# A change to a kernel

A Trainium2 kernel in Tile. Each change is traced through the code before it is run; then its result is given, and at the end why.

## The inputs

From the reference program:

~~~python
D_MODEL = 1024
BATCH = 1
SEQ = 512
DEPTH = 1
DN_HEADS = 8
DN_HEAD_DIM = 64
DN_WIDTH = DN_HEADS * DN_HEAD_DIM
DN_CONV = 3
DN_CHUNK = 64
ATT_GROUPS = ((128, 1), (512, 4), (2048, 16))
N_GROUPS = 3
ATT_HEADS_PER_GROUP = 8
ATT_HEAD_DIM = 64
ATT_HEADS = N_GROUPS * ATT_HEADS_PER_GROUP
ATT_WIDTH = ATT_HEADS * ATT_HEAD_DIM
ATT_OUT_WIDTH = ATT_HEADS_PER_GROUP * ATT_HEAD_DIM
ATT_BLOCK = 64
ALIBI_MAX = 8.0
D_FF = 2816
FFN_CONV = 3
IN_PROJ_SIZES = (3 * DN_WIDTH, DN_WIDTH, 2 * DN_HEADS, 2 * DN_HEADS,
                 ATT_WIDTH, ATT_WIDTH, ATT_WIDTH, D_MODEL, D_MODEL)
D_IN_PROJ = 3 * DN_WIDTH + DN_WIDTH + 4 * DN_HEADS + 3 * ATT_WIDTH + 2 * D_MODEL
EPS = 1e-6
NEG_INF = -1e30
kernel_name = "hybrid_deltanet_dilated_attn_convffn_block"
_drawn_inputs = setup_inputs
def setup_inputs(seed: int = 0) -> dict:
    key = jax.random.key(seed)
    ks = jax.random.split(key, 17)
    f32 = jnp.float32
    normal = lambda k, shape, scale: jax.random.normal(k, shape, f32) * scale
    dt = jnp.exp(jax.random.uniform(ks[5], (DEPTH, 2, DN_HEADS), f32, np.log(1e-3), np.log(1e-1)))
    return {
        "x": normal(ks[0], (BATCH, SEQ, D_MODEL), 1.0),
        "norm1_w": 1.0 + normal(ks[1], (DEPTH, D_MODEL), 0.05),
        "w_in": normal(ks[2], (DEPTH, D_MODEL, D_IN_PROJ), D_MODEL ** -0.5),
        "dn_conv_w": normal(ks[3], (DEPTH, DN_CONV, 3 * DN_WIDTH), DN_CONV ** -0.5),
        "dn_a_log": jnp.log(jax.random.uniform(ks[4], (DEPTH, 2, DN_HEADS), f32, 1.0, 16.0)),
        "dn_dt_bias": dt + jnp.log(-jnp.expm1(-dt)),
        "dn_out_norm_w": 1.0 + normal(ks[6], (DEPTH, DN_HEAD_DIM), 0.05),
        "attn_q_norm_w": 1.0 + normal(ks[7], (DEPTH, ATT_HEAD_DIM), 0.05),
        "attn_k_norm_w": 1.0 + normal(ks[8], (DEPTH, ATT_HEAD_DIM), 0.05),
        "w_dn_out": normal(ks[9], (DEPTH, DN_WIDTH, D_MODEL), DN_WIDTH ** -0.5),
        "w_attn_out": normal(ks[10], (DEPTH, ATT_OUT_WIDTH, D_MODEL), ATT_OUT_WIDTH ** -0.5),
        "w_o": normal(ks[11], (DEPTH, D_MODEL, D_MODEL), D_MODEL ** -0.5),
        "norm2_w": 1.0 + normal(ks[12], (DEPTH, D_MODEL), 0.05),
        "w_ffn_up": normal(ks[13], (DEPTH, D_MODEL, 2 * D_FF), D_MODEL ** -0.5),
        "ffn_conv_w": normal(ks[14], (DEPTH, FFN_CONV, 2 * D_FF), FFN_CONV ** -0.5),
        "w_ffn_down": normal(ks[15], (DEPTH, D_FF, D_MODEL), D_FF ** -0.5),
    }
def setup_inputs(seed=0):
    import zlib
    import numpy as np
    out = dict(_drawn_inputs(seed))
    spreads = {}
    factors = {'dn_out_norm_w': 2.862, 'attn_q_norm_w': 8.0, 'attn_k_norm_w': 8.0}
    for name, (base, spread) in spreads.items():
        noise = np.random.default_rng([zlib.crc32(name.encode()), seed]).standard_normal(out[name].shape)
        drawn = base * np.exp(spread * noise) if base else spread * noise
        out[name] = __import__('jax').numpy.asarray(drawn.astype(out[name].dtype))
    for name, factor in factors.items():
        out[name] = (out[name] * factor).astype(out[name].dtype)
    return out
~~~

## The kernel

This version passes the check below. Parts that the changes do not touch are left out, as marked.

~~~python
from contextlib import ExitStack
import numpy as np
import concourse.bass as bass
import concourse.bacc as bacc
import concourse.tile as tile
from concourse import mybir
from concourse.bass_utils import run_bass_kernel_spmd
F32 = mybir.dt.float32
F32R = mybir.dt.float32r
I32 = mybir.dt.int32
AF = mybir.ActivationFunctionType
ALU = mybir.AluOpType
AX = mybir.AxisListType
PSUM = bass.MemoryType.PSUM
DRAM = bass.MemoryType.DRAM
D = 1024
T = 512
KD = 8
EPS = 1e-6
NF = 22
BIG = -1e34
SLOPES = [float(np.float32(2.0) ** np.float32(-8.0 * (i + 1) / 24)) for i in range(24)]
V_N1, V_N2, V_CW, V_FCW = 0, 8, 16, 52
V_WQ, V_WK, V_ONW, V_DT, V_AL, V_END = 184, 185, 186, 187, 203, 219
C_ID, C_BO, C_CUM, C_QKM, C_END = 0, 128, 256, 512, 640
C_G0, C_G1, C_G2, C_AEND = 0, 768, 896, 1024
UNITS = [(0, p) for p in range(4)] + [(g, p) for p in range(4) for g in (1, 2)]
GATES = [(n, d) for n in ("GA", "GB") for d in range(8)]
LAST = 5
SEQ = ([("K", 0), ("Q", 0), ("Q", 1), ("Q", 2), ("U", 0), ("Q", 3)] + [("V", i) for i in range(4)]
       + [("Z", 0), ("U", 1), ("Z", 1), ("Z", 2), ("U", 2), ("Z", 3), GATES[0], ("U", 3)]
       + [("GP", 1), ("U", 4), ("U", 5)] + [x for i in range(6, 11) for x in (GATES[i - 3], ("U", i))] + [("U", 11)]
       + GATES[8:]
       + [(n, d) for n in ("YA", "YB") for d in range(8)] + [("WO", d) for d in range(8)])
LOAD, HOP, TRIP, LATE, SOON, EARLY = 4.5, 3.0, 8.0, 1.7, 0.9, 0.6
PACE = 1.0
TAIL, WARM = 2, 11
NBLK = {"K": 8, "Q": 2, "V": 2, "U": 8, "Z": 2, "YB": 1, "GB": 2, "GP": 4, "YA": 1, "GA": 2, "WO": 2}
WIDTH = {"U": 384, ("U", 0): 416}
class Stream:
    def __init__(self, drv, nc, pool, src, widths, ahead, bufs, tag, on_pool=()):
        self.drv, self.nc, self.pool, self.src, self.widths, self.ahead = drv, nc, pool, src, widths, ahead
        self.on_pool = on_pool
        self.bufs, self.tag = bufs, tag
        self.parts, self.loaded = [], []
        self.at = 0
    def load(self, upto):
        while len(self.loaded) < min(upto, len(self.widths)):
            b = len(self.loaded)
            w, wmax = self.widths[b], self.src.shape[2]
            st = self.pool.tile([128, wmax], F32, name="wst", tag="st" + self.tag, bufs=3)
            self.nc.sync.dma_start(st[:, :w], self.src[b, :, :w])
            self.loaded.append(st)
    def fetch(self, upto):
        nc = self.nc
        while len(self.parts) < min(upto, len(self.widths)):
# ... lines 57 to 61 left out
            hi = self.pool.tile([128, wmax], F32R, name="whi", tag="hi" + self.tag, bufs=self.bufs)
            lo = self.pool.tile([128, wmax], F32R, name="wlo", tag="lo" + self.tag, bufs=self.bufs)
# ... lines 64 to 67 left out
    def block(self, ahead=None):
        self.fetch(self.at + 1 + (self.ahead if ahead is None else ahead))
        r = self.parts[self.at]
        self.parts[self.at] = None
        self.at += 1
        return r
class Tiles:
    def __init__(self, stream, per):
        self.s, self.per, self.i, self.cur = stream, per, 0, None
    def next(self):
        if self.i % self.per == 0:
            self.cur = self.s.block()
        j = (self.i % self.per) * 128
        self.i += 1
        return self.cur[0][:, j:j + 128], self.cur[1][:, j:j + 128]
class Slots:
    def __init__(self, n):
        self.t = [0.0] * n
    def ready(self, k, now):
        return len(self.t) >= k and sorted(self.t)[k - 1] <= now
    def take(self, k):
        self.t = sorted(self.t)[k:]
class Driver:
    def __init__(self, nc):
        self.nc = nc
        self.now, self.chains = 0.0, []
        self.ready = self.end = 0.0
        self.free = {"V": 0.0, "S": 0.0, "G": 0.0}
    def reset(self):
        self.now = self.ready = self.end = 0.0
        self.free = {"V": 0.0, "S": 0.0, "G": 0.0}
    def charge(self, e, us):
        t = max(self.free[e], self.ready) + us
        self.free[e] = t
        self.end = max(self.end, t)
    def V(self, n, k=1):
        self.charge("V", k * max(0.28, 0.08 + n * 1.2e-3))
        return self.nc.vector
    def S(self, n, k=1):
        self.charge("S", k * (0.2 + n * 0.83e-3))
        return self.nc.scalar
    def G(self, n):
        self.charge("G", 0.15 + n * 2.2e-3)
        return self.nc.gpsimd
    def pe(self, us):
        self.now += us
        self.ready = max(self.ready, self.now) + 0.2
        self.end = max(self.end, self.ready)
    def add(self, gen, delay=0.0):
        c = [gen, self.now + delay, True, None]
        self.chains.append(c)
        return c
    def step(self, c):
        self.ready = self.end = max(self.now, c[1])
        r = next(c[0], False)
        if r is False:
            c[2] = False
            self.chains.remove(c)
        else:
            end = max(self.end, self.now)
            late = LATE if r == "pe" else SOON if r == "soon" else None
            c[1], c[3] = (end + (r or 0.0), None) if late is None else (end + late, end + EARLY)
        self.ready = self.end = self.now
    def due(self, ahead=0.3):
        batch = False
        while True:
            d = [c for c in self.chains if c[1] <= self.now + ahead or batch and c[3] and c[3] <= self.now]
            if not d:
                return
            c = min(d, key=lambda c: c[1])
            batch = batch or c[3] is not None
            self.step(c)
    def dense(self, cost):
        self.now += cost
        self.ready = self.end = self.now
        self.due()
    def next(self):
        d = min(self.chains, key=lambda c: c[1])
        self.now = max(self.now, d[1])
        self.step(d)
    def until(self, done):
        while not done():
            self.next()
    def finish(self, c):
        self.until(lambda: not c[2])
    def room(self, slots, k=1, spare=0):
        while not slots.ready(k + spare, self.now + 0.3):
            yield 0.3
        slots.take(k)
    def need(self, slots, k=1):
        while not slots.ready(k, self.now + 0.3):
            if len(slots.t) >= k:
                self.now = max(self.now, min(sorted(slots.t)[k - 1], min([c[1] for c in self.chains], default=1e9)))
                self.due(0.0)
            else:
                self.next()
        slots.take(k)
    def give(self, slots, k=1):
        slots.t += [self.end] * k
def hybrid(tc, A, out):
    nc = tc.nc
    ctx = ExitStack()
    def pool(stack, name, side=None, **kw):
        kw.setdefault("reuse_waits", "tile")
        if side:
            kw["side"] = side
        return stack.enter_context(tc.tile_pool(name=name, bufs=1, **kw))
    ctx.enter_context(tc.manual_schedule())
    drv = Driver(nc)
    V, S, G, pe = drv.V, drv.S, drv.G, drv.pe
    cp = pool(ctx, "cp")
    tp = pool(ctx, "tp")
    pd = ctx.enter_context(tc.tile_pool(name="pd", bufs=4, space=PSUM))
    pg = ctx.enter_context(tc.tile_pool(name="pg", bufs=4, space=PSUM))
    dr = ctx.enter_context(tc.tile_pool(name="dr", bufs=1, space=DRAM))
    wp = pool(ctx, "wp")
    n1ctx = ExitStack()
    def dense_ps():
        return pd.tile([128, 512], F32, name="dps", tag="d")
    def small_ps():
        return pg.tile([128, 512], F32, name="gps", tag="g")
    T2, PG, PD = Slots(6), Slots(4), Slots(4)
    def t2(name):
        return tp.tile([128, T], F32, name=name, tag="t2", bufs=6)
    def split(hi, lo, x):
        S(512).activation(hi, x, AF.Copy)
        V(512).tensor_tensor(lo, x, hi.bitcast(F32), ALU.subtract)
    def newton(y, x, tmp, scale, bias):
        n = x.shape[-1]
        V(n).tensor_scalar(x, x, scale, bias, op0=ALU.mult, op1=ALU.add)
        V(n).tensor_scalar(y.bitcast(I32), x.bitcast(I32), -0.5, float(0x5f3759df), op0=ALU.mult, op1=ALU.add)
        for _ in range(3):
            V(n).tensor_mul(tmp, x, y)
            V(n).scalar_tensor_tensor(tmp, tmp, -0.5, y, op0=ALU.mult, op1=ALU.mult)
            V(n).scalar_tensor_tensor(y, tmp, 1.5, y, op0=ALU.add, op1=ALU.mult)
    vec = cp.tile([128, V_END], F32, name="vec")
    con = cp.tile([128, C_END], F32, name="con")
    ident = con[:, C_ID:C_ID + 128]
    nc.sync.dma_start(vec, A["vec"])
    ones = cp.tile([128, 128], F32, name="ones")
    nc.gpsimd.memset(ones, 1.0)
    ws = Stream(drv, nc, wp, A["wa"], [WIDTH.get(x, WIDTH.get(x[0], 512)) for x in SEQ for _ in range(NBLK[x[0]])], 3, 5, "a",
                {b for b, n in enumerate(n for n, _ in SEQ for _ in range(NBLK[n])) if n in ("U", "Q", "V", "Z", "GA", "GB", "GP")})
    wt = Tiles(ws, 4)
    hh, hl = [None] * KD, [None] * KD
    flags = {}
    def parts(k, n):
        hh[k] = cp.tile([128, T], F32R, name="h" + n, tag=f"hh{k}")
        hl[k] = cp.tile([128, T], F32R, name="l" + n, tag=f"hl{k}")
    def hidden(k, xk):
        parts(k, "h")
        w = vec[:, V_N1 + k:V_N1 + k + 1]
        nc.scalar.activation(hh[k], xk, AF.Copy, scale=w)
        nc.vector.scalar_tensor_tensor(hl[k], xk, w, hh[k].bitcast(F32), op0=ALU.mult, op1=ALU.subtract)
    used = []
    def by_classes():
        xr = []
        for k in range(KD):
            while len(xr) < min(k + 2, KD):
                yield from drv.room(T2)
                xr.append(t2("xk"))
                nc.sync.dma_start(xr[-1], A["xt"][:, len(xr) - 1, :])
            while k not in used:
                yield 0.3
            drv.add(by_class(k, xr[k]), -2.0)
    def by_class(k, xk):
        w = vec[:, V_N1 + k:V_N1 + k + 1]
        V(512).scalar_tensor_tensor(xk, xk, w, rstd_[0], op0=ALU.mult, op1=ALU.mult)
        yield -2.0
        parts(k, "r")
        xo = xk.rearrange("p (j r) -> p r j", r=4)
        ho, lo = (a.rearrange("p (r j) -> p r j", r=4) for a in (hh[k], hl[k]))
        S(1024).activation(ho, xo, AF.Copy)
        yield -2.0
        V(900).tensor_tensor(lo, xo, ho.bitcast(F32), ALU.subtract)
        drv.give(T2)
        flags["class", k] = True
        if k == 2:
            flags["rewrite"] = True
        if k == KD - 1:
            del flags["rewrite"]
    acc = cp.tile([128, T], F32, name="acc", tag="rstd")
    def mm3(ps, wh, wl, xh, xl, first, last):
        nc.tensor.matmul(ps, wh, xh, start=first, stop=False)
        nc.tensor.matmul(ps, wh, xl, start=False, stop=False)
        nc.tensor.matmul(ps, wl, xh, start=False, stop=last)
    kps = [dense_ps() for _ in range(4)]
    warm = small_ps()
    for _ in range(WARM):
        nc.tensor.matmul(warm[:, 0:128], ones, ones, start=True, stop=True)
    xs = []
    def load_x(upto):
        while len(xs) < min(upto, KD):
            xs.append(t2("xk"))
            nc.sync.dma_start(xs[-1], A["xt"][:, len(xs) - 1, :])
    load_x(1)
    ws.load(1)
    load_x(2)
    for k in range(KD):
        xk = xs[k]
        ws.fetch(min(k + 2, 8))
        load_x(k + 3)
# ... lines 270 to 284 left out
    rtok = cp.tile([128, 2, 4], F32, name="rtok")
    rtmp = cp.tile([128, 2, 4], F32, name="rtmp")
    rstd_ = []
    def rownorm():
# ... lines 289 to 302 left out
        rstd_.append(cp.tile([128, T], F32, name="rstd", tag="rstd"))
# ... lines 304 to 306 left out
    wqk = cp.tile([128, 1], F32, name="wqk")
    nc.vector.scalar_tensor_tensor(wqk, vec[:, V_WQ:V_WQ + 1], 0.125, vec[:, V_WK:V_WK + 1],
                                   op0=ALU.mult, op1=ALU.mult)
    onwh = cp.tile([128, 1], F32, name="onwh")
# ... lines 311 to 314 left out
    kq = nb.tile([128, 4, 4, 2, 2, 64], F32, name="kq", tag="a")
    cx = nb.tile([128, 2, 4, 8, 64], F32, name="cx", tag="b")
    kt = nb.tile([128, 4, 512], F32, name="kt", tag="c")
    sm = n1.tile([128, 13, 64], F32, name="sm")
    egd = n1.tile([128, 2, 4, 2, 4], F32, name="egd")
    na = n1.tile([128, 2, 8], F32, name="na")
    def cm_dense(rhs_h, rhs_l, n, ps=None):
        if ps is None:
            drv.need(PD)
            ps = dense_ps()
        for k in range(n):
            wh, wl = wt.next()
            mm3(ps, wh, wl, rhs_h(k), rhs_l(k), k == 0, k == n - 1)
            drv.dense(0.695)
        return ps
    def h_dense(ps=None):
        return cm_dense(lambda k: hh[k], lambda k: hl[k], KD, ps)
    def pair_dense():
        drv.need(PD, 2)
        ps = [dense_ps(), dense_ps()]
        for k0 in (0, 4):
            for i in range(2):
                wh, wl = ws.block()
                for k in range(k0, k0 + 4):
                    drv.until(lambda: ("class", k) in flags)
                    c = slice((k - k0) * 128, (k - k0) * 128 + 128)
                    mm3(ps[i], wh[:, c], wl[:, c], hh[k], hl[k], k == 0, k == KD - 1)
                    drv.dense(0.695)
        return ps
    def conv(src, w0, scale_bc):
        w = [vec[:, w0 + i:w0 + i + 1] for i in range(3)]
        pre = t2("pre")
        V(512).tensor_tensor(pre, src, scale_bc, ALU.mult)
        yield pre
        y = t2("cy")
        S(512).activation(y, pre, AF.Copy, scale=w[1])
        yield y
        V(512).scalar_tensor_tensor(y[:, 1:], pre[:, :-1], w[0], y[:, 1:], op0=ALU.mult, op1=ALU.add)
        V(512).scalar_tensor_tensor(y[:, :-1], pre[:, 1:], w[2], y[:, :-1], op0=ALU.mult, op1=ALU.add)
        yield y
    def begin(gen):
        c = drv.add(gen)
        drv.step(c)
    done = {"Q": 0, "K": 0, "V": 0}
    def qkv_tile(n, m, dst, ps, slots):
        while not rstd_:
            yield 0.3
        yield from drv.room(T2, 1, 2)
        tiles = []
# ... lines 364 to 372 left out
        S(512).activation(th, y, AF.Tanh, scale=0.5)
# ... lines 374 to 380 left out
    DIAG = ((0, 0), (1, 1), (0, 1), (1, 0))
    HALF = [slice(0, 64), slice(64, 128)]
# ... lines 383 to 390 left out
    pre0 = n1.tile([128, 2048], F32, name="pre0", tag="tmp")
    ab = pre0[:, 0:128].rearrange("p (s c) -> p s c", s=4)
    def decays():
        row = lambda i: pre0[:, T + i * 64:T + i * 64 + 64]
# ... lines 395 to 399 left out
        for f in range(2):
            for hf in range(2):
                d = f ^ hf
                P = HALF[hf]
# ... lines 404 to 412 left out
        V(64).tensor_scalar(z, u, 2.0, None, op0=ALU.add)
# ... lines 414 to 419 left out
        V(64).scalar_tensor_tensor(sp, sp, 2.0, z, op0=ALU.add, op1=ALU.mult)
        V(64).scalar_tensor_tensor(sp, x, 0.0, sp, op0=ALU.max, op1=ALU.add)
# ... lines 422 to 450 left out
        pt = small_ps()
# ... lines 452 to 456 left out
        for hf in range(2):
            yield
            nc.sync.dma_start(dgd[:, :, hf].rearrange("f s (h t) -> (f s) h t", h=8), gT[:, hf * 64:hf * 64 + 64])
    def sumsq(ps, dst):
        yield from drv.room(T2)
        sq = t2("sq")
        S(512).activation(sq, ps, AF.Square)
        yield
        V(512).tensor_reduce(dst, h8(sq), axis=AX.X, op=ALU.add)
        drv.give(T2)
    ssk = sm[:, SSK].rearrange("p (a s h) -> p a s h", a=2, s=4)
    rq, rk, xk_ = sm[:, RK, 0:32], sm[:, RK, 32:64], sm[:, SSK, 32:64]
    def transposes(src):
        ps = small_ps()
        for p in range(4):
            nc.tensor.transpose(ps[:, p * 128:p * 128 + 128], src(p).rearrange("p f t -> p (f t)"), ident)
        pe(0.6)
        return ps
# ... lines 475 to 487 left out
    def q_norms():
# ... lines 489 to 493 left out
        ps = small_ps()
# ... lines 495 to 507 left out
        V(64).scalar_tensor_tensor(ph2(BT), ph2(BT), 1.0, bc2(tm), op0=ALU.add, op1=ALU.mult)
        V(64).tensor_scalar(sm[:, AA], sm[:, BT], -0.5, None, op0=ALU.mult)
        V(64).scalar_tensor_tensor(sm[:, NRM, 0:32], xk_, 0.5, rk, op0=ALU.mult, op1=ALU.mult)
        for i, own in ((PRE, 0), (POST, 1)):
            G(64).memset(sm[:, i], 1.0)
            for f in range(2):
                P = HALF[f ^ own]
# ... lines 515 to 519 left out
    qd = rp.tile([128, 2, 4, 8, 64], F32, name="qd", tag="a")
    vt = rp.tile([128, 4, 512], F32, name="vt")
    actx = ExitStack()
    ap_ = pool(actx, "att", "right")
    acon = ap_.tile([128, C_AEND], F32, name="acon")
    dgd = dr.tile([2, 4, 2, T], F32, name="dgd")
    daw = dr.tile([4, 24, 128], F32, name="daw")
    dob = dr.tile([4, 128, T], F32, name="dob")
    dog = dr.tile([4, 128, T], F32, name="dog")
    dst = dr.tile([4, 2, T, 4], F32, name="dst")
    ogs, stats, obs_, spilled = {}, {}, [], []
    def att_dense(g, p, before):
# ... lines 532 to 536 left out
        def mm(i, k):
            wh, wl = parts[k]
            c = slice(i * 128, i * 128 + 128)
            mm3(pss[i][:, :width], hh[k][:, c], hl[k][:, c], wh[:, 0:width], wl[:, 0:width], k == 0, k == KD - 1)
            drv.dense(0.53)
# ... lines 542 to 553 left out
        for i in range(4):
            for k in range(KD - TAIL, KD):
                mm(i, k)
            if i == 0:
                before()
                qk = ap_.tile([128, 4, 256], F32, name="qk", tag="qk", bufs=1)
                v = ap_.tile([128, 5, 128], F32, name="v", tag="v", bufs=2)
# ... lines 561 to 581 left out
    def att_norms(u, qk):
        g, p = UNITS[u]
        if g == 0:
            stats[p] = ap_.tile([128, 3, 4, 2, 2], F32, name="stat", tag="stat", bufs=4)
        yield from drv.room(T2, 2)
        ss = ap_.tile([128, 3, 16], F32, name="ass", tag="ass", bufs=2)
# ... lines 588 to 591 left out
        for i in range(2):
            V(512).tensor_reduce(ss[:, 0, i * 8:i * 8 + 8], sqs[i].rearrange("p i (a c) -> p i a c", c=64),
                                 axis=AX.X, op=ALU.add)
        drv.give(T2, 2)
        yield
# ... lines 597 to 599 left out
        V(1024).tensor_tensor(qk4, qk4, ss[:, 1].rearrange("p (i a) -> p i a", a=4)[:, :, :, None]
                              .to_broadcast([128, 4, 4, 64]), ALU.mult)
        yield "pe"
        while u and not flags.get(("scores", u - 1)):
            yield 0.5
        pad = 64 if g == 0 else 0
        yield from drv.room(PG, 2)
        qT = ap_.tile([128, 2, T], F32R, name="qT", tag="qT", bufs=1)
        kT = ap_.tile([128, 2, T + 128], F32R, name="kT", tag="kT", bufs=1)
        pq, pk = small_ps(), small_ps()
        for i in range(4):
            nc.tensor.transpose(pq[:, i * 128:(i + 1) * 128], qk[:, i, 0:128], ident)
        for i in range(4):
            nc.tensor.transpose(pk[:, i * 128:(i + 1) * 128], qk[:, i, 128:256], ident)
        pe(1.0)
        kh, kl = kT[:, 0, pad:pad + T], kT[:, 1, pad:pad + T]
        if g == 0:
            G(64).memset(kT[:, :, 0:64].bitcast(F32), 0.0)
            G(64).memset(kT[:, :, 576:640].bitcast(F32), 0.0)
        S(512).activation(qT[:, 0], pq, AF.Copy)
        S(512).activation(kh, pk, AF.Copy, scale=wqk)
        yield -0.4
        V(512).tensor_tensor(qT[:, 1], pq, qT[:, 0].bitcast(F32), ALU.subtract)
        V(512).scalar_tensor_tensor(kl, pk, wqk, kh.bitcast(F32), op0=ALU.mult, op1=ALU.subtract)
        drv.give(PG, 2)
        flags["qk", u] = qT, kT
        yield
        flags["split", u] = True
    def att_softmax(u, v):
        g, p = UNITS[u]
        stat = stats[p]
        while not flags.get(("split", u)):
            yield 0.3
        qT, kT = flags["qk", u]
        w = 256 if g == 0 else 128
        nt = 512 // w
        sbs, pts = {}, {}
        def scores(b):
            if b == 0:
                yield "pe"
            yield from drv.room(PG, 2)
            pss = [small_ps().rearrange("p (t c) -> p t c", t=nt) for _ in range(2)]
            for t in range(nt):
                i = (b + t) * 128
                for n, (x, y) in enumerate(((0, 0), (0, 1), (1, 0))):
                    for h in range(2):
                        H = slice(h * 64, h * 64 + 64)
                        nc.tensor.matmul(pss[h][:, t], qT[H, x, i:i + 128], kT[H, y, i:i + w],
                                         start=(n == 0), stop=(n == 2))
            if g == 0:
                rel = acon[:, C_G0 + b * 128:C_G0 + b * 128 + 512].rearrange("p (t c) -> p t c", t=2)
            else:
                c0 = C_G1 if g == 1 else C_G2
                rel = acon[:, None, c0:c0 + 128].to_broadcast([128, 4, 128])
            pe(1.5)
            for h in range(2):
                sb = sbs[b, h] = ap_.tile([128, nt, w], F32, name="sb", tag="sb", bufs=3)
                V(512).scalar_tensor_tensor(sb, rel, SLOPES[g * 8 + 2 * p + h], pss[h], op0=ALU.mult, op1=ALU.add)
                drv.give(PG)
                V(512).tensor_reduce(stat[:, g, b:b + nt, h, 0], sb, axis=AX.X, op=ALU.max, negate=True)
                if h == 0:
                    drv.add(exps(b, 0), drv.end - drv.now)
            if b or nt == 4:
                flags["scores", u] = True
            yield
            yield from exps(b, 1)
        def exps(b, h):
            for t in range(nt):
                st = stat[:, g, b + t, h]
                S(w, 1.15).activation(sbs[b, h][:, t], sbs[b, h][:, t], AF.Exp, bias=st[:, 0:1], accum_out=st[:, 1:2])
            yield
            flags["exp", u, b, h] = True
        def turns(b):
            while ("exp", u, b, 0) not in flags or ("exp", u, b, 1) not in flags:
                yield 0.3
            yield "pe"
            yield from drv.room(PG, 2)
            for h in range(2):
                pv = small_ps()
                pt = pts[b, h] = ap_.tile([128, nt, w], F32, name="pt", tag="pt", bufs=2)
                sbf, ptf = sbs[b, h].rearrange("p t c -> p (t c)"), pt.rearrange("p t c -> p (t c)")
                for c in range(0, 512, 128):
                    nc.tensor.transpose(pv[:, c:c + 128], sbf[:, c:c + 128], ident)
                pe(0.5)
                if h:
                    S(512).activation(ptf, pv, AF.Copy)
                else:
                    V(512).tensor_copy(ptf, pv)
                drv.give(PG)
        def values(b):
            yield from drv.room(PG)
            po = small_ps()
            for t in range(nt):
                for c in range(w // 128):
                    for h in range(2):
                        H = slice(h * 64, h * 64 + 64)
                        nc.tensor.matmul(po[H, t * 128:t * 128 + 128], v[:, b + t + c, H],
                                         pts[b, h][:, t, c * 128:c * 128 + 128], start=(c == 0), stop=(c == w // 128 - 1))
            pe(0.8)
            if g == 0:
                S(256).activation(o[:, b * 128:b * 128 + 256], po[:, 0:256], AF.Copy)
            else:
                S(512).activation(o.rearrange("p (j r) -> p r j", r=4), po.rearrange("p (r j) -> p r j", r=4), AF.Copy)
            drv.give(PG)
        yield from scores(0)
        while g == 1 and p and combs[p - 1][2]:
            yield 0.5
        o = ogs[g, p] = ap_.tile([128, T], F32, name="og", tag="og", bufs=3)
        yield from turns(0)
        if g == 0:
            due = drv.end + LATE
            yield from scores(2)
            yield max(0.0, due - drv.now)
            yield from values(0)
            yield
            yield from turns(2)
        yield "pe"
        yield from values(0 if g else 2)
        flags["done", u] = True
        yield
        if g == 0:
            nc.sync.dma_start(dog[p], o)
    def combine(p):
        stat = stats[p]
        yield
        nstat = ap_.tile([128, 3, 4, 2, 2], F32, name="nstat")
        for g in (1, 2):
            nc.sync.dma_start(dst[p, g - 1].rearrange("(i r) c -> i (r c)", r=4),
                              stat[:, g].rearrange("p r h c -> p (r h c)"))
        yield HOP
        for g in (1, 2):
            nc.sync.dma_start(nstat[:, g].rearrange("p a h c -> p a (h c)"),
                              dst[p, g - 1].rearrange("(a p) c -> p a c", p=128))
        V(16).tensor_copy(nstat[:, 0], stat[:, 0])
        yield HOP
        al = ap_.tile([128, 3, 4, 2], F32, name="al")
        nM = ap_.tile([128, 4, 2], F32, name="nM")
        tt = ap_.tile([128, 4, 2], F32, name="tt")
        V(16).tensor_tensor(nM, nstat[:, 0, :, :, 0], nstat[:, 1, :, :, 0], ALU.min)
        V(16).tensor_tensor(nM, nM, nstat[:, 2, :, :, 0], ALU.min)
        for g in range(3):
            V(16).tensor_tensor(al[:, g], nM, nstat[:, g, :, :, 0], ALU.subtract)
        yield
        S(24).activation(al, al, AF.Exp)
        yield
        for g in range(3):
# ... lines 746 to 749 left out
        aw = ap_.tile([128, 3, 2, 4], F32, name="aw")
        V(16).tensor_tensor(aw, al.rearrange("p g a h -> p g h a"),
                                tt.rearrange("p a h -> p h a")[:, None].to_broadcast([128, 3, 2, 4]), ALU.mult)
        yield "pe"
        yield from drv.room(PG)
        yield from drv.room(T2)
        ps = small_ps()
        nc.tensor.transpose(ps[0:24, 0:128], aw.rearrange("p g h a -> p (g h a)"), ident)
        pe(0.3)
# ... lines 759 to 763 left out
        o = ogs[0, p] = ap_.tile([128, T], F32, name="og", tag="og", bufs=3)
# ... lines 765 to 790 left out
    vT = nv.tile([128, 4, 4, 2, 64], F32, name="vT")
    def v_tokens():
        for s in range(4):
            yield from drv.room(PG)
            ps = transposes(lambda p: vT[:, p, s])
            V(512).tensor_tensor(h8(vt[:, s]), h8(ps), bc64(sm[:, NRM, s * 8:s * 8 + 8]), ALU.mult)
            drv.give(PG)
            yield 0.5
        vctx.close()
    def gram(s):
        yield from drv.room(PG, 2)
        pg_ = [small_ps(), small_ps()]
        for p in range(4):
            for e, hf in DIAG:
                R = HALF[e]
# ... lines 806 to 819 left out
    def masks(f, s):
        G(512).tensor_tensor(cx[:, f, s], cx[:, f, s], bc64(hs(AA, f, s)), ALU.mult)
        c = C_QKM + f * 64
        G(512).tensor_tensor(qd[:, f, s], qd[:, f, s], con[:, None, c:c + 64].to_broadcast([128, 8, 64]), ALU.mult)
        yield
    dgs = {}
    def gram_pre(s):
        for f in range(2):
            dg = dgs[s, f] = nv.tile([128, T], F32, name="dg", tag="dg", bufs=2)
            for hf in range(2):
                nc.sync.dma_start(dg[HALF[hf]], dgd[f, s, hf][None].to_broadcast([64, T]))
        yield LOAD
        for f in range(2):
            dg = dgs[s, f]
            V(512).tensor_tensor(h8(dg), h8(dg), bc64(hs(GS, f, s)), ALU.subtract)
            V(512).scalar_tensor_tensor(dg, dg, -1.0, dg, op0=ALU.mult, op1=ALU.min)
            yield
            S(512).activation(dg, dg, AF.Exp)
    def chain():
# ... lines 839 to 857 left out
        dl = dr.tile([128, 2, 32, 32], F32, name="dl")
        dx = dr.tile([2, 128, 2, 32, 32], F32, name="dx")
        lt = n3.tile([128, 2, 32, 32], F32, name="lt", tag="lt")
        xi = n3.tile([128, 2, 32, 32], F32, name="xi", tag="xi")
        tmp = n1.tile([128, 2048], F32, name="tmp", tag="tmp")
# ... lines 863 to 865 left out
        for f in range(2):
            for a in range(2):
                for b in range(2):
                    P = slice(a * 64 + b * 32, a * 64 + b * 32 + 32)
# ... lines 870 to 884 left out
        xt_ = n3.tile([128, 2, 32, 32], F32, name="xt_", tag="lt")
# ... lines 886 to 890 left out
        aux = n1.tile([128, 2, 32, 32], F32, name="aux", tag="tmp")
        cxf = cx.rearrange("p f s h t -> p f (s h) t")
        for f in range(2):
            for a in range(2):
                fwd = f == a
                for b in range(2):
                    P = slice(a * 64 + b * 32, a * 64 + b * 32 + 32)
# ... lines 898 to 900 left out
                P = slice(a * 64 + b * 32, a * 64 + b * 32 + 32)
# ... lines 902 to 906 left out
        qt = n3.tile([128, 2, 32, 32], F32, name="qt", tag="xi")
# ... lines 908 to 930 left out
        for f, blk in enumerate(blks):
            for n0 in (0, 16):
# ... lines 933 to 942 left out
                for i, (P0, P1, fwd) in enumerate(blk):
                    PO = P0 if fwd else P1
# ... lines 945 to 954 left out
        oo = n1.tile([128, 4, 512], F32, name="oo", tag="tmp")
# ... lines 956 to 959 left out
        for st in range(8):
            f, s = (0, st) if st < 4 else (1, 7 - st)
            hv = [HALF[f], HALF[1 - f]]
            vs = n5.tile([128, 512], F32, name="vs", tag="vs", bufs=2)
            G(512).tensor_tensor(h8(vs), h8(vt[:, s]), bc64(hs(PRE, f, s)), ALU.mult)
            r = vs
            if st:
# ... lines 967 to 973 left out
                r = n5.tile([128, 512], F32, name="r", tag="r", bufs=1)
# ... lines 975 to 983 left out
            for h in range(8):
                for d in range(2):
                    P = hv[d]
# ... lines 987 to 989 left out
            if st < 7:
                w2 = n5.tile([128, 512], F32, name="w2", tag="w2", bufs=1)
                V(512).tensor_tensor(h8(w2), h8(pw), bc64(hs(PO2, f, s)), ALU.mult)
                w1 = n5.tile([128, 512], F32, name="w1", tag="w1", bufs=1)
# ... lines 994 to 1003 left out
                Sn = n5.tile([128, 2, 4, 64], F32, name="S", tag="S", bufs=2)
# ... lines 1005 to 1014 left out
            else:
                w1 = n5.tile([128, 512], F32, name="w1", tag="w1", bufs=1)
# ... lines 1017 to 1023 left out
            for h in range(8):
                for d in range(2):
                    P = hv[d]
                    nc.tensor.matmul(po[P, h * 64:h * 64 + 64], qd[P, f, s, h], w1[P, h * 64:h * 64 + 64],
                                     start=True, stop=True)
            if st:
# ... lines 1030 to 1035 left out
                t3 = n5.tile([128, 512], F32, name="t3", tag="t3", bufs=1)
# ... lines 1037 to 1058 left out
    def norms():
        for u in range(12):
            while u not in soft:
                yield 0.3
            yield from att_norms(u, soft[u][0])
    def queue():
        for u in range(12):
            while u not in soft:
                yield 0.3
            yield from att_softmax(u, soft[u][1])
            g, p = UNITS[u]
            if g == 2:
                combs[p] = drv.add(combine(p))
    drv.add(norms())
    att = drv.add(queue())
    def att_unit(u):
        def before():
            drv.until(lambda: (u == 0 or ("qk", u - 1) in flags) and (u < 2 or ("done", u - 2) in flags))
        soft[u] = att_dense(*UNITS[u], before)
    dsz = dr.tile([4, 128, T], F32, name="dsz")
    dgt = dr.tile([16, 128, T], F32, name="dgt")
    def out_gate(p, ps):
# ... lines 1081 to 1085 left out
        th = t2("zth")
        S(512).activation(th, z, AF.Tanh, scale=0.5)
        S(512).activation(z, z, AF.Copy, scale=onwh)
        yield
        V(512).scalar_tensor_tensor(z, th, 1.0, z, op0=ALU.add, op1=ALU.mult)
        yield
        S(0).dma_start(dsz[p], z)
        drv.give(T2, 2)
    def gate(i, ps, classes):
        yield from drv.room(T2)
        t = t2("gt")
        if classes:
            S(1024).activation(t.rearrange("p (j r) -> p r j", r=4), ps.rearrange("p (r j) -> p r j", r=4), AF.Tanh,
                               scale=0.5)
            drv.give(PD)
        else:
            V(512).tensor_tensor(t, ps, rstd_[0], ALU.mult)
            drv.give(PD)
            yield
            S(512).activation(t, t, AF.Tanh, scale=0.5)
        S(0).dma_start(dgt[i], t)
        drv.give(T2)
    order = SEQ[1:SEQ.index(("YA", 0))]
    classes = False
    def dense(n, i):
        if n == "U":
            att_unit(i)
        elif n == "Q" and i < 3:
            drv.need(PG)
            begin(qkv_tile("Q", i, kq[:, i, :, 1], h_dense(small_ps()), PG))
            if i == 1:
                nc.sync.dma_start(acon, A["acon"])
        elif n == "Q":
            begin(qkv_tile("Q", i, kq[:, i, :, 1], h_dense(), PD))
        elif n == "V":
            begin(qkv_tile("V", 8 + i, vT[:, i], h_dense(), PD))
        elif n == "GP":
            for j, ps in enumerate(pair_dense()):
                begin(gate(i + j, ps, True))
        elif n == "Z":
            begin(out_gate(i, h_dense()))
# ... lines 1127 to 1136 left out
    ob2 = nb.tile([128, 2, 4, T], F32R, name="ob2", tag="a")
    oa2 = nb.tile([128, 2, 4, T], F32R, name="oa2", tag="b")
    sz = nb.tile([128, 4, 512], F32, name="sz", tag="c")
    ga = rp.tile([128, 8, T], F32, name="ga", tag="a")
# ... lines 1141 to 1144 left out
    def reload():
        for p in spilled:
            yield from drv.room(T2)
            x = t2("xo")
            nc.sync.dma_start(x, dob[p])
            yield LOAD
            split(obh[:, p], obl[:, p], x)
            drv.give(T2)
# ... lines 1153 to 1155 left out
    def post():
        fo = n1.tile([128, 5, 32], F32, name="fo")
# ... lines 1158 to 1203 left out
    mh = mp.tile([128, KD, T], F32R, name="mh")
    ml = mp.tile([128, KD, T], F32R, name="ml")
    gb = []
    def load_gb(upto):
        while len(gb) < min(upto, KD):
            gb.append(t2("gb"))
            nc.sync.dma_start(gb[-1], dgt[KD + len(gb) - 1])
# ... lines 1211 to 1214 left out
        V(512).scalar_tensor_tensor(b, b, 1.0, yb, op0=ALU.add, op1=ALU.mult)
# ... lines 1216 to 1222 left out
    x1 = xp.tile([128, KD, T], F32, name="x1")
    h2h = [cp.tile([128, T], F32R, name="h2h", tag=f"hh{k}") for k in range(KD)]
    h2l = [cp.tile([128, T], F32R, name="h2l", tag=f"hl{k}") for k in range(KD)]
    xs.clear()
    acc2 = xp.tile([128, T], F32, name="acc2")
# ... lines 1228 to 1230 left out
        xk = xs[d]
        ps = cm_dense(lambda k: mh[:, k], lambda k: ml[:, k], KD)
# ... lines 1233 to 1248 left out
    def norm2():
        ps = small_ps()
# ... lines 1251 to 1255 left out
        ps = small_ps()
        for i in range(4):
            nc.tensor.transpose(ps[:, i * 128:i * 128 + 128], rtok[:, 0, i:i + 1].to_broadcast([128, 128]), ident)
        rstd2 = cp.tile([128, T], F32, name="rstd2", tag="rstd")
        nc.vector.tensor_copy(rstd2, ps)
        rs_.append(rstd2)
    def up():
        return cm_dense(lambda k: h2h[k], lambda k: h2l[k], KD)
    def conved(ps, w0, scale_bc):
        y = None
        for t in conv(ps, w0, scale_bc):
            if y is None:
                drv.give(PD)
            y = t
        return y
# ... lines 1271 to 1274 left out
    ah = f2.tile([128, 11, T], F32R, name="ah")
    al_ = f2.tile([128, 11, T], F32R, name="al_")
    t2 = lambda name: f2.tile([128, T], F32, name=name, tag="f2", bufs=6)
# ... lines 1278 to 1292 left out
def prep(inputs):
# ... lines 1294 to 1299 left out
    def cm(w):
        k, m = w.shape[0] // 128, w.shape[1] // 128
        return w.reshape(k, 128, m, 128).transpose(2, 0, 1, 3)
    def rows(t):
        return list(t.reshape(-1, 4, 128, 128).transpose(0, 2, 1, 3).reshape(-1, 128, 512))
    src = {"Q": cm(wqkv[:, :512]), "V": cm(wqkv[:, 1024:]), "Z": cm(wz), "GB": cm(wgb), "GA": cm(wga),
           "YB": cm(f("w_attn_out")[0]), "YA": cm(f("w_dn_out")[0]), "WO": cm(f("w_o")[0])}
    blocks = []
    for n, i in SEQ:
# ... lines 1309 to 1321 left out
        blocks += new
    wa = np.zeros((len(blocks), 128, 512), np.float32)
    for i, b in enumerate(blocks):
        wa[i, :, :b.shape[1]] = b
    up = f("w_ffn_up")[0]
    ug, uu = cm(up[:, :2816]), cm(up[:, 2816:])
    upt = np.stack([ug, uu], 1).reshape(2, 11 * 2 * 8, 128, 128)
    dn = f("w_ffn_down")[0].reshape(2, 11, 128, 8, 128).transpose(0, 3, 1, 2, 4).reshape(2, 88, 128, 128)
    tiles = np.concatenate([upt[0], dn[0], upt[1], dn[1]])
    wb = tiles.reshape(-1, 8, 128, 128).transpose(0, 2, 1, 3).reshape(-1, 128, 1024)
    col = lambda v: v.reshape(-1, 128).T
    pc = lambda w: w.reshape(3, -1, 128).transpose(2, 1, 0).reshape(128, -1)
    two = lambda v: np.concatenate([v, v])[:, None]
    fc = f("ffn_conv_w")[0].reshape(3, 2, NF, 128).transpose(3, 2, 1, 0).reshape(128, -1)
    def phase(v):
        r = np.stack([v, v[::-1]])
        return np.repeat(r.transpose(1, 0, 2).reshape(2, 16), 64, axis=0)
    vec = np.concatenate([col(f("norm1_w")[0]), col(f("norm2_w")[0]), pc(f("dn_conv_w")[0]), fc,
                          two(f("attn_q_norm_w")[0]), two(f("attn_k_norm_w")[0]), two(f("dn_out_norm_w")[0]),
                          phase(f("dn_dt_bias")[0]), phase(f("dn_a_log")[0])], axis=1)
    assert vec.shape[1] == V_END
    i = np.arange(128)[:, None]
    j = np.arange(128)[None, :]
    jj = np.arange(256)[None, :] - 64
    rel = np.abs(i - jj)
    base = np.where(rel <= 64, -rel, BIG)
    g0 = [np.where(jj >= 0, base, BIG), base, np.where(jj < 128, base, BIG)]
    rel = np.abs(i - j)
    g1 = np.where(rel <= 64, -4.0 * rel, BIG)
    g2 = np.where((i - j) % 4 == 0, -4.0 * rel, BIG)
    same = i // 64 == j // 64
    pre, suf = same & (i <= j), same & (i >= j)
    low = j < 64
    cum0 = np.where(low, pre, suf)
    cum1 = np.where(low, suf, pre)
    f64 = np.arange(64)[None, :]
    fm, bm = f64 >= i % 64, f64 <= i % 64
    m0 = np.where(i < 64, fm, bm)
    m1 = np.where(i < 64, bm, fm)
    con = np.concatenate([np.eye(128), same, cum0, cum1, m0, m1], axis=1)
    acon = np.concatenate(g0 + [g1, g2], axis=1)
    assert con.shape[1] == C_END and acon.shape[1] == C_AEND
    xt = x.T.reshape(8, 128, T).transpose(1, 0, 2)
    r = {"xt": xt, "vec": vec, "con": con, "acon": acon, "wa": wa, "wb": wb}
    return {k: np.ascontiguousarray(v.astype(np.float32)) for k, v in r.items()}
def kernel(**inputs):
    arrays = prep(inputs)
    nc = bacc.Bacc("TRN2", target_bir_lowering=False, num_devices=1)
    A = {n: nc.dram_tensor("in_" + n, a.shape, F32, kind="ExternalInput").ap() for n, a in arrays.items()}
    out = nc.dram_tensor("out_0_dram", (128, KD, T), F32, kind="ExternalOutput").ap()
    with tile.TileContext(nc) as tc:
        hybrid(tc, A, out)
    r = run_bass_kernel_spmd(nc, [{"in_" + n: a for n, a in arrays.items()}], core_ids=[0])
    o = r.results[0]["out_0_dram"]
    return np.ascontiguousarray(o.transpose(2, 1, 0)).reshape(1, T, D)
~~~

## The check

Each version is built for the chip and then run in the instruction-level simulator with its race detector on. The run must end, and the outputs must be finite and agree with the reference within bounds. A version can fail by a data race, a semaphore race, a deadlock, NaN or inf, wrong values, a read of memory that it has not written, or a refusal by the build. The simulator fills memory that was never written with NaN and refuses most reads of bytes that still belong to an earlier tile. Tile gives a tile its slot at its first write; tiles of one tag take their slots in the order in which the code first writes them, while other ready work may be reordered; a deadlock over slots is found when the kernel is built.

## Change 1, to the kernel above

~~~diff
--- before.py
+++ after.py
@@ -23,7 +23,7 @@
 V_N1, V_N2, V_CW, V_FCW = 0, 8, 16, 52
 V_WQ, V_WK, V_ONW, V_DT, V_AL, V_END = 184, 185, 186, 187, 203, 219
 C_ID, C_BO, C_CUM, C_QKM, C_END = 0, 128, 256, 512, 640
-C_G0, C_G1, C_G2, C_AEND = 0, 768, 896, 1024
+C_G0, C_G1, C_G2, C_AEND = 0, 768, 896, 928
 UNITS = [(0, p) for p in range(4)] + [(g, p) for p in range(4) for g in (1, 2)]
 GATES = [(n, d) for n in ("GA", "GB") for d in range(8)]
 LAST = 5
@@ -219,6 +219,8 @@
         w = vec[:, V_N1 + k:V_N1 + k + 1]
         nc.scalar.activation(hh[k], xk, AF.Copy, scale=w)
         nc.vector.scalar_tensor_tensor(hl[k], xk, w, hh[k].bitcast(F32), op0=ALU.mult, op1=ALU.subtract)
+    tokens = lambda x: x.rearrange("p (a b r) -> p r b a", b=4, r=4)
+    classes_of = lambda x: x.rearrange("p (r b a) -> p r b a", r=4, b=4)
     used = []
     def by_classes():
         xr = []
@@ -235,8 +237,8 @@
         V(512).scalar_tensor_tensor(xk, xk, w, rstd_[0], op0=ALU.mult, op1=ALU.mult)
         yield -2.0
         parts(k, "r")
-        xo = xk.rearrange("p (j r) -> p r j", r=4)
-        ho, lo = (a.rearrange("p (r j) -> p r j", r=4) for a in (hh[k], hl[k]))
+        xo = tokens(xk)
+        ho, lo = (classes_of(a) for a in (hh[k], hl[k]))
         S(1024).activation(ho, xo, AF.Copy)
         yield -2.0
         V(900).tensor_tensor(lo, xo, ho.bitcast(F32), ALU.subtract)
@@ -616,11 +618,15 @@
         if g == 0:
             G(64).memset(kT[:, :, 0:64].bitcast(F32), 0.0)
             G(64).memset(kT[:, :, 576:640].bitcast(F32), 0.0)
-        S(512).activation(qT[:, 0], pq, AF.Copy)
-        S(512).activation(kh, pk, AF.Copy, scale=wqk)
-        yield -0.4
-        V(512).tensor_tensor(qT[:, 1], pq, qT[:, 0].bitcast(F32), ALU.subtract)
-        V(512).scalar_tensor_tensor(kl, pk, wqk, kh.bitcast(F32), op0=ALU.mult, op1=ALU.subtract)
+        if g == 2:
+            S(512).activation(qT[:, 0].bitcast(F32), pq, AF.Copy)
+            V(512).tensor_scalar(kh.bitcast(F32), pk, wqk, None, op0=ALU.mult)
+        else:
+            S(512).activation(qT[:, 0], pq, AF.Copy)
+            S(512).activation(kh, pk, AF.Copy, scale=wqk)
+            yield -0.4
+            V(512).tensor_tensor(qT[:, 1], pq, qT[:, 0].bitcast(F32), ALU.subtract)
+            V(512).scalar_tensor_tensor(kl, pk, wqk, kh.bitcast(F32), op0=ALU.mult, op1=ALU.subtract)
         drv.give(PG, 2)
         flags["qk", u] = qT, kT
         yield
@@ -649,8 +655,7 @@
             if g == 0:
                 rel = acon[:, C_G0 + b * 128:C_G0 + b * 128 + 512].rearrange("p (t c) -> p t c", t=2)
             else:
-                c0 = C_G1 if g == 1 else C_G2
-                rel = acon[:, None, c0:c0 + 128].to_broadcast([128, 4, 128])
+                rel = acon[:, None, C_G1:C_G1 + 128].to_broadcast([128, 4, 128])
             pe(1.5)
             for h in range(2):
                 sb = sbs[b, h] = ap_.tile([128, nt, w], F32, name="sb", tag="sb", bufs=3)
@@ -699,11 +704,56 @@
             if g == 0:
                 S(256).activation(o[:, b * 128:b * 128 + 256], po[:, 0:256], AF.Copy)
             else:
-                S(512).activation(o.rearrange("p (j r) -> p r j", r=4), po.rearrange("p (r j) -> p r j", r=4), AF.Copy)
+                S(512).activation(tokens(o), classes_of(po), AF.Copy)
             drv.give(PG)
-        yield from scores(0)
+        def blocks():
+            yield "pe"
+            yield from drv.room(PG)
+            ps = small_ps()[:, 0:256].rearrange("p (h t c) -> p h t c", h=2, t=4)
+            B = [slice(b * 32, b * 32 + 32) for b in range(4)]
+            q, k = (a[:, 0].bitcast(F32) for a in (qT, kT))
+            for t in range(4):
+                for b in range(4):
+                    for h in range(2):
+                        H, c = HALF[h], slice(t * 128 + b * 32, t * 128 + b * 32 + 32)
+                        nc.tensor.matmul(ps[B[b], h, t], q[H, c], k[H, c], start=True, stop=True)
+            pe(1.6)
+            sb = ap_.tile([128, 2, 4, 32], F32, name="sb", tag="sb", bufs=3)
+            sf = sb.rearrange("p h t c -> p (h t) c")
+            rel = acon[:, None, C_G2:C_G2 + 32].to_broadcast([128, 4, 32])
+            for h in range(2):
+                V(128).scalar_tensor_tensor(sb[:, h], rel, SLOPES[16 + 2 * p + h], ps[:, h], op0=ALU.mult, op1=ALU.add)
+            drv.give(PG)
+            flags["scores", u] = True
+            m = stat[:, 2, :, :, 0].rearrange("p t h -> p h t")
+            V(256).tensor_reduce(m, sb, axis=AX.X, op=ALU.max, negate=True)
+            V(256).tensor_tensor(sb, sb, m[:, :, :, None].to_broadcast([128, 2, 4, 32]), ALU.add)
+            yield
+            S(256).activation(sf, sf, AF.Exp)
+            yield
+            V(256).tensor_reduce(stat[:, 2, :, :, 1].rearrange("p t h -> p h t"), sb, axis=AX.X, op=ALU.add)
+            pt = ap_.tile([128, 2, 4, 32], F32, name="pt", tag="pt", bufs=2)
+            V(256).transpose(pt.rearrange("p h t c -> p (h t c)"), sb.rearrange("p h t c -> p (h t c)"))
+            yield "pe"
+            yield from drv.room(PG)
+            po = small_ps()
+            for t in range(4):
+                for b in range(4):
+                    for h in range(2):
+                        nc.tensor.matmul(po[HALF[h], t * 128 + b * 32:t * 128 + b * 32 + 32], v[B[b], t, HALF[h]],
+                                         pt[B[b], h, t], start=True, stop=True)
+            pe(1.2)
+            S(512).activation(tokens(o), classes_of(po), AF.Copy)
+            drv.give(PG)
+            flags["done", u] = True
+            yield
         while g == 1 and p and combs[p - 1][2]:
             yield 0.5
+        if g == 2:
+            o = ogs[g, p] = ap_.tile([128, T], F32, name="og", tag="og", bufs=3)
+            yield from blocks()
+            return
+        yield from scores(0)
         o = ogs[g, p] = ap_.tile([128, T], F32, name="og", tag="og", bufs=3)
         yield from turns(0)
         if g == 0:
@@ -724,8 +774,9 @@
         yield
         nstat = ap_.tile([128, 3, 4, 2, 2], F32, name="nstat")
         for g in (1, 2):
-            nc.sync.dma_start(dst[p, g - 1].rearrange("(i r) c -> i (r c)", r=4),
-                              stat[:, g].rearrange("p r h c -> p (r h c)"))
+            for b in range(4):
+                nc.sync.dma_start(dst[p, g - 1].rearrange("(a b r) c -> b a (r c)", b=4, r=4)[b],
+                                  stat[b * 32:b * 32 + 32, g].rearrange("p r h c -> p (r h c)"))
         yield HOP
         for g in (1, 2):
             nc.sync.dma_start(nstat[:, g].rearrange("p a h c -> p a (h c)"),
@@ -1095,8 +1146,7 @@
         yield from drv.room(T2)
         t = t2("gt")
         if classes:
-            S(1024).activation(t.rearrange("p (j r) -> p r j", r=4), ps.rearrange("p (r j) -> p r j", r=4), AF.Tanh,
-                               scale=0.5)
+            S(1024).activation(tokens(t), classes_of(ps), AF.Tanh, scale=0.5)
             drv.give(PD)
         else:
             V(512).tensor_tensor(t, ps, rstd_[0], ALU.mult)
@@ -1347,8 +1397,9 @@
     base = np.where(rel <= 64, -rel, BIG)
     g0 = [np.where(jj >= 0, base, BIG), base, np.where(jj < 128, base, BIG)]
     rel = np.abs(i - j)
+    rel = np.abs(4 * (i % 32 - j % 32) + i // 32 - j // 32)
     g1 = np.where(rel <= 64, -4.0 * rel, BIG)
-    g2 = np.where((i - j) % 4 == 0, -4.0 * rel, BIG)
+    g2 = -16.0 * np.abs(i % 32 - np.arange(32)[None, :])
     same = i // 64 == j // 64
     pre, suf = same & (i <= j), same & (i >= j)
     low = j < 64
~~~

### Trace

1. The diff, hunk by hunk.
- `C_AEND` 1024 to 928: `acon` narrows, the G2 table has 32 columns.
- `tokens`, `classes_of`: new views. Token 16a+4b+r maps to class column 128r+32b+a.
- `by_class`: `hh[k]`, `hl[k]` written through the new views.
- `att_norms`: for g == 2, `qT[:, 0]` and `kh` written as F32 bitcasts, no low parts, and `pk` read by VectorE.
- `scores`: for g other than 0, `rel` uses `C_G1` only.
- `values`: output copy through the new views.
- `blocks`: new g == 2 path. One `small_ps` for scores, one for values, tags `sb` and `pt`, `stat[:, 2]`, a VectorE transpose. The `combs` wait moves ahead of `scores(0)`.
- `combine`: four DMAs per group into `dst`.
- `gate`: new views.
- `prep`: new `rel` for `g1`, new `g2`.

2. Constants. `g0` is 3×256 = 768 columns, `g1` is 128, `g2` is [128, 32]. The sum is 928 = `C_AEND`, and `C_G2:C_G2 + 32` is 896:928. The count agrees.

3. Permutation. Is it consistent? Token 21 = 16·1+4·1+1 has a=1, b=1, r=1 and class column 128+32+1 = 161. Both views have shape [p, 4, 4, 32] in the order r, b, a, three free dims. In class block r, row i has j-index 4(i%32)+i//32, so the new `rel` is the old |Δj|, and `g1` keeps `-4.0 * rel` with the window 64. For dilation 16 the keys share r and b, the distance is 16|Δa|, at most 496, inside the half window 1024, so `g2` needs no mask. `values`, `gate` and `by_class` all use the same pair of views. `att_dense` and `dense` are partly left out.

4. `combine`. For b, `dst` row (a b r) = 16a+4b+r receives partition 32b+a, with r from the `stat` tile index. Shapes are [32, 16] on both sides, and (r c) is contiguous: 16 floats. Four values of b cover all 512 rows before the read into `nstat`, and `dst` is a pool tile tracked by Tile. Nothing is left unwritten.

5. `att_norms` for g == 2. `pad` is 0, so `kh = kT[:, 0, 0:512]`. `blocks` reads `k[H, c]` with c ending at 3·128+3·32+32 = 512, only plane 0, all written. ScalarE reads `pq` while VectorE reads `pk`: two live PSUM tiles, so two banks. The readers take both as F32 through `bitcast(F32)`, matching the writes. `wqk` is a [128, 1] fp32 pointer scalar, legal.

6. Score matmuls in `blocks`, operands. `nc.tensor.matmul(ps[B[b], h, t], q[H, c], k[H, c], start=True, stop=True)` has K = 64, M = 32, N = 32. Inputs start at partition 0 or 64, the output at 0, 32, 64 or 96. The Trainium skill, "TensorE: Matmul & The Clock Gate", lists these as tile positions, measures a 4×4 packing, and says the row position comes from the operands' start partition. So h=0 is row tile 0 and h=1 is row tile 64. Each matmul is its own group and overwrites, so the cleared written-bits lose no sum.

7. Score matmuls, banks. `ps = small_ps()[:, 0:256]` is a single tile, one 2 KiB bank. Column offset is h·128+t·32 floats.
- t=0, b=0, h=0: row tile 0, partitions 0–31, columns 0–31.
- t=0, b=0, h=1: row tile 64, partitions 0–31, columns 128–159.
- t=2, b=1: h=0 columns 64–95, h=1 columns 192–223, both on partitions 32–63.
- t=3, b=3: h=0 columns 96–127, h=1 columns 224–255, both on partitions 96–127.

Does anything separate the h=0 and h=1 matmuls of a pair? They are consecutive, write the same bank and quadrant, and come from different row tiles. The Trainium skill, "PSUM — Partial Sum Buffer", states that different row tiles may not access one bank at the same time, that software must synchronise them, and that such a pair raised the collision error at four or more fp32 columns; here there are 32. Matmuls start and end in program order, but different row tiles run overlapped. Tile gives two TensorE writes to one tile queue order only, and the printed loop has no wait between the pair. The existing `scores` gives each head its own bank with `pss = [small_ps()... for _ in range(2)]`; `blocks` drops that separation. This is a bank conflict at the very first pair.

8. Softmax part. `sb[:, h]` takes `rel` from SBUF and `ps[:, h]` from PSUM, one PSUM input, shape [128, 4, 32]. All 256 columns of `ps` are written on all four quadrants. `m` receives the negated maximum, is added with a broadcast, and `Exp` follows; the sum goes to `stat[:, 2, :, :, 1]`. Both SBUF inputs of the add start at partition 0. `stat[:, 2]` is then fully written before `combine(p)`, which `queue` starts after the unit returns. Smaller tiles under tags `sb` and `pt` need no more space.

9. VectorE transpose. It acts on independent 32×32 blocks: [128, 256] gives for quadrant b and block (h, t) keys on partitions and queries on columns. `v[B[b], t, HALF[h]]` holds keys 128t+32b+a on the same partitions, as far as the old `values` use of `v[:, b + t + c, H]` shows. The arithmetic is right.

10. Value matmuls. K = 32, row tile 32b, output `po[HALF[h], ...]` in one bank. For t=0: (b=0, h=0) writes partitions 0–63, columns 0–31; (b=0, h=1) partitions 64–127; (b=1, h=0), row tile 32, partitions 0–63 again, columns 32–63. Row tiles 0 and 32 reach the same bank and quadrants two instructions apart with no wait. The last trip, b=2 against b=3, repeats it. A second conflict of the same kind, later than step 7.

11. Slots and flags. `blocks` takes one `PG` slot twice and gives each back. It sets `("scores", u)` and `("done", u)`, which `att_norms` and `before` await. `o` is first written at the end of `blocks`; `og` has three slots as before. With the wait moved up, unit (1, p) holds `scores(0)` until `combine(p-1)` ends. The printed lines of `combine` need `PG`, `T2`, an `og` slot and finished units; its tail is left out. The removed `yield -0.4` is pacing only. No cycle shows in the printed lines.

12. Weighing. Indices, masks, coverage and slots close. Two faults remain, both unsynchronised TensorE writes from different row tiles into one bank and quadrant. The score pair of step 7 comes first, in unit 5, the first with g == 2, and is present on every schedule because the two matmuls are adjacent in program order. A builder refusal of the small-tile fp32 matmuls is not shown by the printed lines. The forecast is a PSUM bank conflict reported as a data race at `ps[B[0], 0, 0]` against `ps[B[0], 1, 0]`.

Verdict before the run: it fails with a data race (chance of passing: 10 in 100).

### Result

The version failed with a data race.

~~~text
PsumBankConflict: PSUM bank conflict (core 0): PE WRITE(gps_3337) and the earlier PE WRITE(gps_3337) both use PSUM bank 7, partitions 0-31, and nothing orders them: the earlier instruction is PE instruction #1571 and engine PE is only synchronized with PE instructions through #1555. PSUM collision: two Tensor Engine matmuls from different row tiles (stationary operands at SBUF partitions 0 and 64, tiling mode 64x32) write the same PSUM bank quadrant (partitions 0-31 and 0-31) without ordering. The PE array runs different row tiles of one tiling mode concurrently; on trn2 this is NRT error 1004 (PSUM_COLLISION) at 4 or more fp32 columns per matmul and silently wrong sums at 1-2 columns.
Prior Instruction I-3338 :  PE Matmult wait:S[Activation_49]>=332 out=[dt.float32@gps_3337_set:[[512, 32], [1, 32]]] in=[dt.float32@kT_3294_set:[[1280, 64], [1, 32]], dt.float32@qT_3293_set:[[1024, 64], [1, 32]]] start_tensor_calc=True stop_tensor_calc=True tile_size=(64, 32) tile_position=(0, 0) 
Current Instruction I-3339 :  PE Matmult out=[dt.float32@gps_3337_set+128:[[512, 32], [1, 32]]] in=[dt.float32@kT_3294_set+81920:[[1280, 64], [1, 32]], dt.float32@qT_3293_set+65536:[[1024, 64], [1, 32]]] start_tensor_calc=True stop_tensor_calc=True tile_size=(64, 32) tile_position=(64, 0) 
~~~

## Why change 1 failed

Another version passed the same check. Against the failing version:

~~~diff
--- before.py
+++ after.py
@@ -708,22 +708,26 @@
             drv.give(PG)
         def blocks():
             yield "pe"
-            yield from drv.room(PG)
-            ps = small_ps()[:, 0:256].rearrange("p (h t c) -> p h t c", h=2, t=4)
+            yield from drv.room(PG, 2)
+            ps = [small_ps()[:, 0:128].rearrange("p (t c) -> p t c", t=4) for _ in range(2)]
             B = [slice(b * 32, b * 32 + 32) for b in range(4)]
             q, k = (a[:, 0].bitcast(F32) for a in (qT, kT))
             for t in range(4):
                 for b in range(4):
                     for h in range(2):
                         H, c = HALF[h], slice(t * 128 + b * 32, t * 128 + b * 32 + 32)
-                        nc.tensor.matmul(ps[B[b], h, t], q[H, c], k[H, c], start=True, stop=True)
+                        nc.tensor.matmul(ps[h][B[b], t], q[H, c], k[H, c], start=True, stop=True)
             pe(1.6)
             sb = ap_.tile([128, 2, 4, 32], F32, name="sb", tag="sb", bufs=3)
             sf = sb.rearrange("p h t c -> p (h t) c")
+            pt = []
+            for h in range(2):
+                pt.append(ap_.tile([128, 4, 128], F32, name="pt", tag="pt", bufs=2))
+                G(512).memset(pt[h], 0.0)
             rel = acon[:, None, C_G2:C_G2 + 32].to_broadcast([128, 4, 32])
             for h in range(2):
-                V(128).scalar_tensor_tensor(sb[:, h], rel, SLOPES[16 + 2 * p + h], ps[:, h], op0=ALU.mult, op1=ALU.add)
-            drv.give(PG)
+                V(128).scalar_tensor_tensor(sb[:, h], rel, SLOPES[16 + 2 * p + h], ps[h], op0=ALU.mult, op1=ALU.add)
+            drv.give(PG, 2)
             flags["scores", u] = True
             m = stat[:, 2, :, :, 0].rearrange("p t h -> p h t")
             V(256).tensor_reduce(m, sb, axis=AX.X, op=ALU.max, negate=True)
@@ -732,16 +736,15 @@
             S(256).activation(sf, sf, AF.Exp)
             yield
             V(256).tensor_reduce(stat[:, 2, :, :, 1].rearrange("p t h -> p h t"), sb, axis=AX.X, op=ALU.add)
-            pt = ap_.tile([128, 2, 4, 32], F32, name="pt", tag="pt", bufs=2)
-            V(256).transpose(pt.rearrange("p h t c -> p (h t c)"), sb.rearrange("p h t c -> p (h t c)"))
+            for b in range(4):
+                for h in range(2):
+                    V(128).transpose(pt[h][B[b], :, B[b]], sb[B[b], h])
             yield "pe"
             yield from drv.room(PG)
             po = small_ps()
             for t in range(4):
-                for b in range(4):
-                    for h in range(2):
-                        nc.tensor.matmul(po[HALF[h], t * 128 + b * 32:t * 128 + b * 32 + 32], v[B[b], t, HALF[h]],
-                                         pt[B[b], h, t], start=True, stop=True)
+                for h in range(2):
+                    nc.tensor.matmul(po[HALF[h], t * 128:t * 128 + 128], v[:, t, HALF[h]], pt[h][:, t], start=True, stop=True)
             pe(1.2)
             S(512).activation(tokens(o), classes_of(po), AF.Copy)
             drv.give(PG)
~~~

The score loop of `blocks` writes both heads into one tile, `ps = small_ps()[:, 0:256]`, so into one bank. With `h` innermost, `matmul(ps[B[b], h, t], q[H, c], k[H, c], ...)` issues h=0 (row tile 0) and then h=1 (row tile 64) onto the same 32 partitions. The message names the first pair: I-3338, and I-3339 at offset +128 (h·128 floats), both on partitions 0-31 of bank 7, with no wait on I-3339. The rule stands in the message and in the Trainium skill, "PSUM — Partial Sum Buffer", which agree: different row tiles of one tiling mode run at the same time and must not write one bank quadrant unsynchronised. `scores` also alternates row tiles, protected by one `small_ps()` per head.

The repair does likewise: `ps` becomes two tiles, written as `ps[h][B[b], t]`, so each bank sees one row tile. That is a cure. It also replaces the K=32 value matmuls, whose row tiles 32b shared `po`, by K=128 matmuls on `pt[h][:, t]`, zeroed by `memset` and filled on the diagonal blocks; that second conflict was not run, and the passing version lacks it.

The fault is real on a chip too: that page measures error 1004 at four or more fp32 columns, and these matmuls write 32.

The trace in hindsight. The forecast was right. Step 7 decided it: it placed t=0, b=0, h=0 and h=1 on row tiles 0 and 64, partitions 0–31, columns 0–31 and 128–159 of one bank, the pair that the message prints. The result settles the doubt left in step 12: the build accepted the small-tile fp32 matmuls and the run reached the first score pair. The second conflict of step 10 was not run, since the run stopped earlier; the passing version removes those matmuls. Step 9 inferred the layout of `v` from its old use, `att_dense` being partly left out, and step 11 rested on the left-out tail of `combine`.

To carry over. When a change packs small-K matmuls into one PSUM tile, list for neighbouring matmuls the operands' start partition and the output's bank and quadrant. Different start partitions in one tiling mode onto the same bank quadrant need separate PSUM tiles, or a wait or an explicit drain between them.
